# A change to a kernel

A Trainium2 kernel in raw Bass. Each change is traced through the code before it is run; then its result is given, and at the end why.

## The inputs

From the reference program:

~~~python
D_MODEL = 2048
BATCH = 1
SEQ = 256
DEPTH = 1
GRID_W = 64
CTX_LEN = 256
MIX_WIDTH = D_MODEL
DA_HEADS = 8
DA_QK_DIM = 64
DA_V_DIM = 2 * DA_QK_DIM
DA_WIDTH = DA_HEADS * DA_V_DIM
NA_HEADS = 8
NA_HEAD_DIM = 128
NA_WIDTH = NA_HEADS * NA_HEAD_DIM
NA_WIN_ROWS = 8
NA_WIN_COLS = 16
Q_BLOCK = 128
ROPE_BASE = 10000.0
NORM_EPS = 1e-6
SUBLN_EPS = 1e-5
IN_COLS = 4 * DA_WIDTH + 4 * NA_WIDTH
NA_OFF = 4 * DA_WIDTH
CHUNK = 64
D_MIX = D_MODEL
D_CONV = D_MIX // 2
D_MLSTM = D_MIX - D_CONV
CONV_K = 3
M_HEADS = 8
M_HEAD_DIM = D_MLSTM // M_HEADS
D_IN = 3 * D_CONV + 4 * D_MLSTM + 2 * M_HEADS
PEER_HEADS = 8
N_KEYS = 128
N_EXPERTS = N_KEYS * N_KEYS
PEER_TOPK = 16
PEER_QDIM = 256
PEER_HALF = PEER_QDIM // 2
PEER_BLOCK = 128
ALPHA = (2 * DEPTH) ** 0.25
BETA = (8 * DEPTH) ** -0.25
LN_EPS = 1e-5
_drawn_inputs = setup_inputs
def setup_inputs(seed=0):
    out = dict(first_inputs(seed))
    for name, value in second_inputs(seed + 1).items():
        if name != "x":
            out[name + "_2"] = value
    return out
def setup_inputs(seed=0):
    import zlib
    import numpy as np
    out = dict(_drawn_inputs(seed))
    spreads = {}
    factors = {'norm_g': 8.0,
     'b_mod': 3.572,
     'lam_q1': 8.0,
     'lam_k1': 8.0,
     'lam_q2': 3.851,
     'lam_k2': 8.0,
     'subln_g': 8.0,
     'rpb': 8.0,
     'ln_in_b_2': 4.67,
     'conv_b_2': 8.0,
     'mh_norm_g_2': 5.159,
     'ln1_b_2': 5.065,
     'ln2_b_2': 5.616}
    for name, (base, spread) in spreads.items():
        noise = np.random.default_rng([zlib.crc32(name.encode()), seed]).standard_normal(out[name].shape)
        drawn = base * np.exp(spread * noise) if base else spread * noise
        out[name] = __import__('jax').numpy.asarray(drawn.astype(out[name].dtype))
    for name, factor in factors.items():
        out[name] = (out[name] * factor).astype(out[name].dtype)
    return out
~~~

## The kernel

This version passes the check below. Parts that the changes do not touch are left out, as marked.

~~~python
import concourse.bass as bass
from concourse import mybir
from contextlib import ExitStack, contextmanager
T = 256
D = 2048
P = 128
KT = D // P
TT = T // P
WA = 1024
HEADS = 8
SLAB = 1024
LAMBDA_INIT = 0.2
MASKED = -1e30
# ... lines 14 to 20 stand in the diff
C_KEEP, C_ALL = 512, 1224
H_OFFSET = 212960
@contextmanager
def loop(eng, count, step=1):
    with eng.Fori(0, count // step) as i:
        yield i * step if step > 1 else i
def peer_block_kernel(nc, io):
    F, R = mybir.dt.float32, mybir.dt.float32r
# ... lines 29 to 32 left out
    ds = bass.ds
# ... lines 34 to 37 left out
    def sem(name):
        used.append(nc.alloc_semaphore(name=name))
        return used[-1]
# ... lines 41 to 51 left out
    with ctx:
        def keep(name, shape, dt=F):
            return ctx.enter_context(nc.sbuf_tensor(name, shape, dt))
        raw = keep("raw", [P, NRAW, SLAB])
# ... lines 56 to 58 left out
        hi_ready = lasting_sem("hi_ready")
        lo_ready = lasting_sem("lo_ready")
        multiplied = lasting_sem("multiplied")
# ... lines 62 to 64 left out
        def past(reg, n, scale=1):
            return n if reg is None else (reg if scale == 1 else reg * scale) + n
        def pairs(eng, before, body, items=2 * HEADS):
# ... lines 68 to 77 left out
        def raw_wait(eng, slab):
            reg, off = slab
            if reg is None:
                eng.wait_ge(raw_ready[off % NRAW], 16 * (off // NRAW + 1))
            else:
                eng.wait_ge(raw_ready[off % NRAW], reg * 4 + 16 * (off // NRAW + 1))
# ... lines 84 to 97 left out
        def round_slab(act, reg, m):
            raw_wait(act, (reg, m))
            for x, half in enumerate(HALVES):
                act.wait_ge(multiplied, halves(reg, m) + (x + 1))
                act.activation(w_hi[m % 2][:, half], raw[:, m % NRAW, half], ACT.Copy).then_inc(hi_ready, 1)
        def split_slab(dve, reg, m):
            for x, half in enumerate(HALVES):
                dve.wait_ge(hi_ready, halves(reg, m) + (x + 1))
                dve.tensor_tensor(w_lo[m % 2][:, half], raw[:, m % NRAW, half], w_hi[m % 2][:, half].bitcast(F),
                                  ALU.subtract).then_inc(lo_ready, 1)
# ... lines 108 to 133 left out
        PS = ctx.enter_context(nc.psum_tensor("PS", [P, 8, 512], F))
        cst = keep("cst", [P, C_KEEP])
        ident = cst[:, C_IDENT:C_IDENT + P]
# ... lines 137 to 149 left out
        def chain(eng, name):
# ... lines 151 to 155 left out
                eng.wait_ge(chains[name][0], chains[name][1])
# ... lines 157 to 163 stand in the diff
        src_in2 = lambda n: io["w_in2_s"][n]
        src_out2 = lambda n: io["w_out2_s"][n]
# ... lines 166 to 169 left out
        src_v_end = lambda n: v_view[N_V - 4 + (0, 2, 1, 3)[n - (N_V - 4)]]
# ... lines 171 to 177 stand in the diff
        BANKS = (0, 1, 2, 3)
# ... lines 179 to 276 left out
        def finish_piece(dve, hz, n, par, par_in, made):
# ... lines 278 to 282 left out
            piece = hz[:, t, c * 512:(c + 1) * 512]
# ... lines 284 to 289 stand in the diff
            def buf(name, shape, dt=F, where=first):
                return where.enter_context(nc.sbuf_tensor(name, shape, dt))
            csta = buf("csta", [P, C_ALL - C_KEEP])
            perm = csta[:, C_PERM - C_KEEP:C_PERM - C_KEEP + P]
# ... lines 294 to 300 stand in the diff
            lam = buf("lam", [P, 8])
            o_at = nc.sbuf_base
            o_a = buf("o_a", [P, TT, WA])
# ... lines 304 to 390 left out
                        def square(t):
                            act.wait_ge(x_in[t], 16)
                            if t:
                                act.wait_ge(sq, t)
                            act.activation(junk[:, :], xs[:, t, :], ACT.Square, accum_out=ms[:, t, 0:1]).then_inc(sq, 1)
# ... lines 396 to 591 left out
            def project(half_name, q_sb, k_sb, v_sb, g_sb, rope, nxt, ph, more_loads):
# ... lines 593 to 595 left out
                acc_free, copied, permuted, perm_free, mean, root = (
                    sem(f"{x}_{n}") for x in ("acc_free", "copied", "permuted", "perm_free", "mean", "root"))
# ... lines 598 to 606 stand in the diff
                        load_slabs(sp, src, base[n], NRAW, N_WIN_A)
                        load_slabs(sp, nxt[0], nxt[1], 0, NRAW)
# ... lines 609 to 614 stand in the diff
                        act.sem_inc(acc_free, 2)
                        for part, dst, width in ((0, q_sb, T), (1, k_sb, 2 * T)):
                            m1 = m0 + 16 * part
                            with loop(act, HEADS, 2) as j:
                                for u in range(2):
# ... lines 620 to 628 left out
                                    act.activation(staged[:, u, :], PS[:, u, 0:T], ACT.Copy).then_inc(acc_free, 1)
                        for part, dst, nt in ((2, v_sb, 4), (3, g_sb, 2)):
# ... lines 631 to 643 stand in the diff
                                wait_multiplied(act, None, m1 + 8)
# ... lines 645 to 649 left out
                    def _(dve):
                        if rope:
# ... lines 652 to 682 stand in the diff
                            m1 = m0 + 16 * part
                            with loop(pe, HEADS, 2) as j:
                                for u in range(2):
                                    pe.wait_ge(acc_free, j + (8 * part + u + 1))
# ... lines 687 to 692 left out
                        for part, nt in ((2, 4), (3, 2)):
                            for c in range(2):
                                m1 = m0 + 16 * part + 8 * c
                                if part == 2 and c == 1:
                                    pe.wait_ge(acc_free, 18)
                                    if rope:
                                        pe.wait_ge(perm_free, 18)
                                if part == 3:
                                    pe.wait_ge(copied, c + 1)
# ... lines 702 to 731 stand in the diff
                pr = [buf(f"pr_a{i}", [P, 2, 512], F, ph) for i in range(2)]
                at_ = buf("at_a", [P, 2, 512], F, ph)
# ... lines 734 to 751 stand in the diff
                        pool.dma_start(sub_g[:, :], bcast(io["subln_g"])).then_inc(sub_g_in, 16)
                        def stage_head(reg, n):
                            pool.tensor_copy(qs[:, n % 2, :], q_sb[:, past(reg, n), :])
                            pool.tensor_copy(ks[:, n % 2, :], k_sb[:, past(reg, n), :]).then_inc(head_in, 1)
# ... lines 756 to 763 left out
                    def _(pe):
                        def score(reg, e):
# ... lines 766 to 769 left out
                            if e >= 2:
                                pe.wait_ge(exps, past(reg, 2 * (e - 2) + 2, 4))
                            q, k = (q_sb, k_sb) if first_head else (qs, ks)
                            for i in range(2):
                                r = slice(64 * i, 64 * i + 64)
# ... lines 775 to 806 stand in the diff
                            t = e % 2
                            dve.wait_ge(scores, past(reg, e + 1, 2))
                            dve.tensor_reduce(sm[:, t, 0:2], PS[:, 2 * t:2 * t + 2, :], X, ALU.max).then_inc(mx, 1)
                            dve.wait_ge(mx, past(reg, e + 1, 2))
                            dve.tensor_scalar(sm[:, t, 2:4], sm[:, t, 0:2], -0.125, None, ALU.mult).then_inc(nm, 1)
# ... lines 812 to 840 stand in the diff
                        def exponentials(reg, e):
                            t = e % 2
                            act.wait_ge(nm, past(reg, e + 1, 2))
# ... lines 844 to 864 stand in the diff
                        exponentials(None, 1)
                        act.sem_inc(o_squared, 1)
                        for e in range(2):
                            item(None, e)
                        with loop(act, HEADS - 2, 2) as h:
                            for e in range(2, 6):
# ... lines 871 to 879 stand in the diff
                                for i, x in enumerate(("sc_b", "at_b", "atT_b")))
                sm = buf("sm_b", [P, 2, 4], F, ph)
                names = ("head_in", "scores", "biased", "mx", "exps", "recips", "attnT", "attnT_sb", "pv", "o_out")
# ... lines 883 to 896 stand in the diff
                        def stage_head(reg, n):
                            pool.tensor_copy(qs[:, n % 2, :], q_sb[:, past(reg, n), :]).then_inc(head_in, 1)
                        pool.sem_inc(head_in, 1)
# ... lines 900 to 905 left out
                    def _(pe):
                        def score(reg, e):
# ... lines 908 to 913 left out
                            q = q_sb if first_head else qs
                            pe.matmul(PS[:, t, :], q[:, w, t * P:(t + 1) * P], k_sb[:, past(reg, e // 2), :],
# ... lines 916 to 926 stand in the diff
                            for c in range(4):
                                last = pe.transpose(PS[:, 4 + t, c * P:(c + 1) * P], at_[:, t, c * P:(c + 1) * P], ident)
# ... lines 929 to 936 stand in the diff
                                head = e // 2 * P
                                feats = slice(head, head + P) if reg is None else ds(reg * P + head, P)
# ... lines 939 to 943 left out
                    def _(dve):
                        def add_bias(reg, e):
# ... lines 946 to 951 left out
                            dve.tensor_reduce(sm[:, t, 0:1], sc[:, t, :], X, ALU.max, negate=True).then_inc(mx, 1)
# ... lines 953 to 968 stand in the diff
                        def exponential(reg, e):
                            t = e % 2
# ... lines 971 to 994 stand in the diff
                    k_sb = buf(f"k_{n}", [P, HEADS, 2 * T], F, ph)
                    v_sb = buf(f"v_{n}", [P, 4, WA], F, ph)
# ... lines 997 to 1001 left out
                    def more_loads(pool):
                        if n == "b":
# ... lines 1004 to 1013 left out
                            for c in range(16):
                                pool.dma_start(g_blank[:, c, :], h_buf[:, 1, :]).then_inc(g_blanked, 16)
# ... lines 1016 to 1022 stand in the diff
                        if n == "a":
                            attend_a(q_sb, k_sb, v_sb, g_sb, ph2)
# ... lines 1025 to 1027 left out
            with ExitStack() as ph:
                oc_hi = buf("oc_hi", [P, KT, T], R, ph)
                oc_lo = buf("oc_lo", [P, KT, T], R, ph)
                final_g = buf("final_g_b", [P, D], F, ph)
                xb = buf("xb", [P, TT, D], F, ph)
# ... lines 1033 to 1040 stand in the diff
                m0 = base["out"]
                with stage() as blk:
                    @blk.sync
                    def _(sp):
                        load_slabs(sp, src_out, base["out"], NRAW, N_OUT)
                        load_slabs(sp, src_in2, base["in2"], 0, NRAW)
                    @blk.gpsimd
                    def _(pool):
                        clear_last_stage(pool)
                        pool.dma_start(xb[:, :, :], x_tok).then_inc(xin, 16)
                        pool.dma_start(final_g[:, :], bcast(io["final_g"])).then_inc(xin, 16)
                        pool.dma_start(lnc[:, :, :].rearrange("p a b -> p (a b)"), io["ln_cols"]).then_inc(xin, 16)
                        pool.wait_ge(g_blanked, 256)
                        pool.memset(msq[:, :, 4:5], 1e-6 * D).then_inc(padded, 1)
                    @blk.tensor
                    def _(pe):
# ... lines 1057 to 1069 left out
                        for c in range(4):
# ... lines 1071 to 1073 left out
                            for g in range(8 if c < 3 else 6):
                                if c == 0:
                                    pe.wait_ge(cp, g + 1)
# ... lines 1077 to 1089 stand in the diff
                        def turned(b):
# ... lines 1091 to 1095 left out
                        def square(c, t, before):
                            act.wait_ge(resid, before + t + 1)
                            act.wait_ge(squared, before + t)
                            act.activation(junk[:, :], xb[:, t, c * 512:(c + 1) * 512], ACT.Square,
                                           accum_out=msq[:, t, c:c + 1]).then_inc(squared, 1)
# ... lines 1101 to 1104 left out
                        for i in range(N_OUT - 1):
# ... lines 1106 to 1115 stand in the diff
                        square(3, 0, 6)
                        round_slab(act, None, m0 + N_OUT)
# ... lines 1118 to 1126 left out
                    def _(dve):
# ... lines 1128 to 1147 left out
                        def weigh(c, tiles):
                            cs = slice(c * 512, (c + 1) * 512)
                            for t in tiles:
                                i = dve.tensor_tensor(h_buf[:, t, cs], xb[:, t, cs], final_g[:, cs], ALU.mult)
                            step(i)
# ... lines 1153 to 1157 left out
                        for i in range(N_OUT - 1):
# ... lines 1159 to 1163 left out
                                turned(i + 4)
# ... lines 1165 to 1179 stand in the diff
                                gate(c, tiles)
                                dve.sem_inc(gated, 1)
# ... lines 1182 to 1231 left out
        mh_g = buf2("mh_g", [P, WA])
# ... lines 1233 to 1262 left out
        m0 = base["in2"]
# ... lines 1264 to 1270 left out
            def _(sp):
                load_slabs(sp, src_in2, base["in2"], NRAW, N_WIN2)
                load_slabs(sp, src_out2, base["out2"], 0, NRAW)
                load_slabs(sp, src_out2, base["out2"], NRAW, N_OUT2)
                load_slabs(sp, src_wq, base["wq"], 0, NRAW)
# ... lines 1276 to 1599 left out
                def weigh(e):
                    w = e % 2
                    dve.wait_ge(exps, e + 1)
                    if e >= 2:
                        dve.wait_ge(nums, e - 1)
                    dve.scalar_tensor_tensor(ss[:, w, :, :].rearrange("p b t -> p (b t)"), PS[:, w, 0:3 * P], scale,
                                             ee[:, w, :, :].rearrange("p b t -> p (b t)"), ALU.mult, ALU.mult).then_inc(wts, 1)
# ... lines 1607 to 1706 left out
        GB = 2
# ... lines 1708 to 1729 left out
        with ExitStack() as ph:
# ... lines 1731 to 1778 left out
            with stage() as blk:
# ... lines 1780 to 2009 left out
                def _(dve):
# ... lines 2011 to 2042 left out
                    def square(t, half):
                        return eq[:, t, half, :].rearrange("p (k a) -> p k a", k=TOPK)
# ... lines 2045 to 2169 left out
                    for t in range(TT):
                        for x, cols in enumerate(OUT_PARTS):
# ... lines 2172 to 2179 left out
                            dve.scalar_tensor_tensor(hb[:, t, cols], hb[:, t, cols], mv[:, t, 4:5], par[1][:, cols],
# ... lines 2181 to 2187 stand in the diff
    c = np.zeros((P, C_ALL), np.float32)
    p = np.arange(P)
# ... lines 2190 to 2207 left out
def feature_slabs(w):
    import numpy as np
    n = w.shape[1] // P
    return np.ascontiguousarray(w.reshape(2, 8, P, n, P).transpose(3, 0, 2, 1, 4)).reshape(2 * n, P, SLAB)
def token_slabs(w):
    import numpy as np
    n = w.shape[1] // 512
    return np.ascontiguousarray(w.reshape(8, 2, P, n, 512).transpose(3, 0, 2, 1, 4)).reshape(8 * n, P, SLAB)
def cols(v):
    return v.reshape(-1, P).T
def lay_out(i):
# ... lines 2219 to 2222 left out
    half = lambda o: np.concatenate([feature_slabs(w_in[:, o:o + 2 * WA]), token_slabs(w_in[:, o + 2 * WA:o + 4 * WA])])
    w_mod = i["w_mod"][0]
    shift_w, scale_w = token_slabs(w_mod[:, 0:D]), feature_slabs(w_mod[:, D:2 * D])
    mixed = np.stack([scale_w[0:24], shift_w[8:32]], axis=1).reshape(48, P, SLAB)
    out2 = token_slabs(i["w_out_2"][0]).reshape(4, 8, P, SLAB)
    conv = feature_slabs(w2[:, 0:3 * WA]).reshape(3, 8, 2, P, SLAB).transpose(1, 0, 2, 3, 4).reshape(48, P, SLAB)
    return {
        "x": i["x"][0], "ctx": i["ctx"][0],
        "c_cols": np.stack([cols(i["c"][0]), cols(i["c_ctx"])], axis=2),
# ... lines 2232 to 2241 stand in the diff
        "w_gate_cols": w2[:, 7 * WA:].reshape(KT, P, 16).transpose(1, 0, 2).reshape(P, KT * 16),
        "b_gate": i["b_gate_2"], "mh_g": i["mh_norm_g_2"],
# ... lines 2244 to 2257 left out
    arrays, io = {}, {}
# ... lines 2259 to 2261 left out
        io[name] = nc.dram_tensor(f"in_{name}", a.shape, mybir.dt.from_np(a.dtype), kind="ExternalInput").ap()
# ... lines 2263 to 2266 left out
~~~

## The check

Each version is built for the chip and then run in the instruction-level simulator with its race detector on. The run must end, and the outputs must be finite and agree with the reference within bounds. A version can fail by a data race, a semaphore race, a deadlock, NaN or inf, wrong values, a read of memory that it has not written, or a refusal by the build. The simulator fills memory that was never written with NaN and refuses most reads of bytes that still belong to an earlier tile.

## Change 1, to the kernel above

~~~diff
--- before.py
+++ after.py
@@ -14,7 +14,7 @@
 ALPHA = 2 ** 0.25
 N_KEYS = 128
 TOPK = 16
-N_MOD, N_WIN_A, N_GATE, N_WIN_B, N_OUT, N_WIN2, N_OUT2, N_WQ, N_U, N_V = 64, 64, 16, 64, 32, 112, 32, 32, 256, 256
+N_MOD, N_WIN_A, N_GATE, N_WIN_B, N_OUT, N_WIN2, N_OUT2, N_WQ, N_U, N_V = 64, 64, 32, 64, 32, 112, 32, 32, 256, 256
 NRAW = 4
 C_IDENT, C_ONES, C_TRI, C_IOTA = 0, 128, 256, 384
 C_PERM, C_COS, C_SIN, C_NAMASK, C_EYE8 = 512, 640, 896, 1152, 1216
@@ -157,7 +157,6 @@
             return step
         src_mod = lambda n: io["w_mod_s"][n]
         src_gate = lambda n: io["w_gate_s"][n]
-        src_gate_b = lambda n: io["w_gate_s"][n + N_GATE]
         src_a = lambda n: io["w_in_a"][n]
         src_b = lambda n: io["w_in_b"][n]
         src_out = lambda n: io["w_out_s"][n]
@@ -171,7 +170,7 @@
         OUT_PARTS = [slice(0, 1024), slice(1024, 1536), slice(1536, 2048)]
         base = {}
         at = 0
-        for name, n in (("mod", N_MOD), ("a", N_WIN_A), ("gate", N_GATE), ("b", N_WIN_B), ("gate_b", N_GATE), ("out", N_OUT), ("in2", N_WIN2),
+        for name, n in (("mod", N_MOD), ("a", N_WIN_A), ("b", N_WIN_B), ("out", N_OUT), ("in2", N_WIN2),
                         ("out2", N_OUT2), ("wq", N_WQ), ("u", N_U), ("v", N_V)):
             base[name] = at
             at += n
@@ -284,6 +283,8 @@
             dve.tensor_tensor(piece, piece, par[x][:, c * 512:(c + 1) * 512], (ALU.mult, ALU.add)[x]).then_inc(made, 1)
         h_buf = nc.alloc_sbuf_tensor_at("h_buf", [P, TT, D], F, offset=H_OFFSET)
         stats = keep("stats", [P, TT, 4, 6])
+        gate_sum = h_buf[:, 0, :]
+        gate_raw = h_buf[:, 1, :].rearrange("p (n c) -> p n c", n=2)
         mv = keep("mv", [P, TT, 8])
         lnc = keep("lnc", [P, 4, KT])
         with ExitStack() as first:
@@ -294,7 +295,6 @@
             cos_t = csta[:, C_COS - C_KEEP:C_COS - C_KEEP + T]
             sin_t = csta[:, C_SIN - C_KEEP:C_SIN - C_KEEP + T]
             na_mask = csta[:, C_NAMASK - C_KEEP:C_NAMASK - C_KEEP + 64]
-            gateT = buf("gateT", [P, KT])
             csilu = buf("csilu", [P, KT, 2])
             cc = nc.alloc_sbuf_tensor_at("cc", [P, KT, 2, P // 2], F, offset=H_OFFSET)
             bm = buf("bm", [P, 48 + KT])
@@ -598,9 +598,10 @@
                 if rope:
                     staged = buf(f"staged_{n}", [P, 2, T], F, ph)
                     roped = buf(f"roped_{n}", [P, 2, 2, T], F, ph)
+                    gate_zero, gate_bias, gate_added = (sem(x) for x in ("gate_zero", "gate_bias", "gate_added"))
+                    gate_landed = [sem(f"gate_landed{i}") for i in range(2)]
                 else:
-                    diag = o_b[:, 0, 0:512].rearrange("p (b c) -> p b c", b=4)
-                    diag_made, gate_mm, gate_out = (sem(x) for x in ("diag_made", "gate_mm", "gate_out"))
+                    gate_mm, gate_out = (sem(x) for x in ("gate_mm", "gate_out"))
                 with stage() as blk:
                     @blk.sync
                     def _(sp):
@@ -609,6 +610,14 @@
                     @blk.gpsimd
                     def _(pool):
                         clear_last_stage(pool)
+                        if rope:
+                            pool.memset(gate_sum, 0.0).then_inc(gate_zero, 1)
+                            pool.wait_ge(gate_zero, 1)
+                            pool.dma_start(gate_sum[0:1, :], io["gate_bias"]).then_inc(gate_bias, 16)
+                            for i in range(N_GATE):
+                                if i >= 2:
+                                    pool.wait_ge(gate_added, i)
+                                pool.dma_start(gate_raw[:, i % 2, :], src_gate(i)).then_inc(gate_landed[i % 2], 16)
                         more_loads(pool)
                     @blk.scalar
                     def _(act):
@@ -631,13 +640,12 @@
                             for c in range(2):
                                 m1 = m0 + 16 * part + 8 * c
                                 for g in range(8):
-                                    if m1 + g + 1 < m0 + N_WIN_A:
-                                        round_slab(act, None, m1 + g + 1)
+                                    round_slab(act, None, m1 + g + 1)
                                     if n == "b" and (part, c, g) == (2, 0, 2):
                                         act.wait_ge(mean, 1)
                                         act.activation(ss[:, 0, :, :], ss[:, 1, :, :], ACT.Sqrt).then_inc(root, 1)
                                     gq = (8 * c + g) // 2 - 1
-                                    if n == "b" and part == 3 and g % 2 == 0 and 0 <= gq < 2:
+                                    if n == "b" and part == 3 and g % 2 == 0 and 0 <= gq < 4:
                                         act.wait_ge(gate_mm, gq + 1)
                                         act.activation(gate_b[:, gq * 512:(gq + 1) * 512], PS[:, 6 + gq % 2, :], ACT.Copy)\
                                            .then_inc(gate_out, 1)
@@ -652,31 +660,45 @@
                             dve.sem_inc(perm_free, 2)
                         step = chain(dve, f"dve_{n}")
                         rotated = sem(f"rotated_{n}")
-                        for part, dst in ((0, q_sb), (1, k_sb)):
+                        def gate_piece(i):
+                            k, half = i // 2, i % 2
+                            if i == 0:
+                                dve.wait_ge(gate_bias, 16)
+                            else:
+                                dve.wait_ge(gate_added, i)
+                            dve.wait_ge(gate_landed[i % 2], 16 * (i // 2 + 1))
+                            at = gate_sum[:, half * SLAB:(half + 1) * SLAB]
+                            dve.scalar_tensor_tensor(at, gate_raw[:, i % 2, :], csilu[:, k, 0:1], at, ALU.mult, ALU.add)\
+                               .then_inc(gate_added, 1)
+                        def two_heads(reg, j, part, dst):
                             m1 = m0 + 16 * part
+                            for s in range(4):
+                                split_slab(dve, None if reg is None else reg * 2, m1 + 2 * j + s + 1)
+                                if rope and part == 1:
+                                    gate_piece(2 * j + s)
+                            for u in range(2 if rope else 0):
+                                dve.wait_ge(permuted, past(reg, j + 8 * part + u + 1))
+                                dve.tensor_tensor(roped[:, u, 0, :], staged[:, u, :], cos_t, ALU.mult)
+                                dve.tensor_tensor(roped[:, u, 1, :], PS[:, 2 + u, 0:T], sin_t, ALU.mult).then_inc(rotated, 1)
+                                dve.wait_ge(rotated, past(reg, j + 8 * part + u + 1))
+                                dve.tensor_tensor(dst[:, past(reg, j + u), 0:T], roped[:, u, 0, :], roped[:, u, 1, :], ALU.add)\
+                                   .then_inc(perm_free, 1)
+                        with loop(dve, HEADS, 2) as j:
+                            two_heads(j, 0, 0, q_sb)
+                        if rope:
+                            for j in range(0, HEADS, 2):
+                                two_heads(None, j, 1, k_sb)
+                        else:
                             with loop(dve, HEADS, 2) as j:
-                                for s in range(4):
-                                    split_slab(dve, j * 2, m1 + s + 1)
-                                for u in range(2 if rope else 0):
-                                    dve.wait_ge(permuted, j + (8 * part + u + 1))
-                                    dve.tensor_tensor(roped[:, u, 0, :], staged[:, u, :], cos_t, ALU.mult)
-                                    dve.tensor_tensor(roped[:, u, 1, :], PS[:, 2 + u, 0:T], sin_t, ALU.mult).then_inc(rotated, 1)
-                                    dve.wait_ge(rotated, j + (8 * part + u + 1))
-                                    dve.tensor_tensor(dst[:, j + u, 0:T], roped[:, u, 0, :], roped[:, u, 1, :], ALU.add)\
-                                       .then_inc(perm_free, 1)
-                        for g in range(31):
+                                two_heads(j, 0, 1, k_sb)
+                        for g in range(32):
                             split_slab(dve, None, m0 + 32 + g + 1)
+                            if rope and 16 + g < N_GATE:
+                                gate_piece(16 + g)
                             if n == "b":
                                 if g < 2 * HEADS:
                                     mask_bias(dve, g)
                                 weigh_a(dve, step, g, mean, root)
-                                if 16 <= g < 20 and g % 2 == 0:
-                                    gq = (g - 16) // 2
-                                    if gq:
-                                        dve.wait_ge(gate_mm, gq)
-                                    for b in range(4):
-                                        i = dve.tensor_scalar(diag[:, b, :], ident, gateT[:, 4 * gq + b:4 * gq + b + 1], None, ALU.mult)
-                                    i.then_inc(diag_made, 1)
                     @blk.tensor
                     def _(pe):
                         for part, cols in ((0, slice(0, T)), (1, slice(0, 2 * T))):
@@ -702,30 +724,12 @@
                                 b0 = 4 * ((c + 1) % 2)
                                 for g in range(8):
                                     token_slab(pe, [PS[:, b0 + t, :] for t in range(nt)], None, m1 + g, g, x_hi, x_lo)
-                                    if n == "b" and (part, c) == (3, 0) and g % 2 and g < 4:
+                                    if n == "b" and (part, c) == (3, 0) and g % 2:
                                         gq = g // 2
-                                        pe.wait_ge(diag_made, gq + 1)
-                                        for b in range(4):
-                                            last = pe.matmul(PS[:, 6 + gq % 2, b * P:(b + 1) * P], cst[:, C_ONES:C_ONES + P], diag[:, b, :],
-                                                             start=True, stop=True)
-                                        last.then_inc(gate_mm, 1)
-            def gate_slab(pe, reg, s, g0, bank, gate_read):
-                n, half = s // 2, s % 2
-                if half == 0:
-                    pe.wait_ge(gate_read, past(reg, n + 1))
-                raw_wait(pe, (None if reg is None else reg * 2, g0 + s))
-                for j in range(8):
-                    last = pe.matmul(PS[:, bank(n), 0:P], raw[:, (g0 + s) % NRAW, j * P:(j + 1) * P],
-                                     cc[:, 8 * half + j, :, :].rearrange("p w c -> p (w c)"),
-                                     start=(half == 0 and j == 0), stop=(half == 1 and j == 7))
-                last.then_inc(lo_ready, 2)
-            def gate_column(dve, reg, n, g0, k0, bank, gate_read):
-                dve.wait_ge(lo_ready, past(reg, 2 * g0 + 4 * n + 4, 4))
-                k = k0 + n
-                at = slice(k, k + 1) if reg is None else ds(reg + k, 1)
-                dve.tensor_tensor(gateT[:, at], PS[:, bank(n), 0:1],
-                                  bm[:, 32 + k:33 + k] if reg is None else bm[:, ds(reg + (32 + k), 1)],
-                                  ALU.add).then_inc(gate_read, 1)
+                                        if gq >= 2:
+                                            pe.wait_ge(gate_out, gq - 1)
+                                        pe.matmul(PS[:, 6 + gq % 2, :], cst[:, C_ONES:C_ONES + P],
+                                                  gate_sum[:, gq * 512:(gq + 1) * 512], start=True, stop=True).then_inc(gate_mm, 1)
             def attend_a(q_sb, k_sb, v_sb, g_sb, ph):
                 qs = buf("qs_a", [P, 2, T], F, ph)
                 ks = buf("ks_a", [P, 2, 2 * T], F, ph)
@@ -734,18 +738,12 @@
                 atT = buf("atT_a", [P, 2, 512], F, ph)
                 sm = buf("sm_a", [P, 2, 12], F, ph)
                 junk = buf("junk_a", [P, P], F, ph)
-                names = ("head_in", "scores", "mx", "nm", "exps", "recips", "recl", "p1s", "attn", "attnT", "attnT_sb",
+                rc = buf("rc_a", [P, 4, 2], F, ph)
+                names = ("head_in", "scores", "mx", "nm", "exps", "recips", "recl", "attn", "attnT", "attnT_sb",
                          "pv", "o_out", "o_squared", "sub_g_in")
-                (head_in, scores, mx, nm, exps, recips, recl, p1s, attn, attnT, attnT_sb, pv, o_out, o_squared, sub_g_in) = (
+                (head_in, scores, mx, nm, exps, recips, recl, attn, attnT, attnT_sb, pv, o_out, o_squared, sub_g_in) = (
                     sem("a_" + x) for x in names)
-                g0 = base["gate"]
-                gate_read = sem("a_gate_read")
-                bank = lambda n: 5 + 2 * (n % 2)
                 with stage() as blk:
-                    @blk.sync
-                    def _(sp):
-                        load_slabs(sp, src_gate, base["gate"], NRAW, N_GATE)
-                        load_slabs(sp, src_b, base["b"], 0, NRAW)
                     @blk.gpsimd
                     def _(pool):
                         clear_last_stage(pool)
@@ -775,32 +773,39 @@
                                 last = pe.matmul(PS[:, 2 * t + i, :], q[r, w, t * P:(t + 1) * P], k[r, w, :],
                                                  start=True, stop=True)
                             last.then_inc(scores, 1)
-                        def start():
-                            pe.sem_inc(o_out, 2)
-                            pe.sem_inc(multiplied, 2 * N_GATE)
-                            score(None, 0)
-                            score(None, 1)
-                            pe.sem_inc(gate_read, 2)
-                            gate_slab(pe, None, 0, g0, bank, gate_read)
-                        def item(reg, e):
+                        def turn(reg, e):
                             t = e % 2
-                            if reg is not None or e + 2 < 2 * HEADS:
-                                score(reg, e + 2)
                             pe.wait_ge(attn, past(reg, e + 1, 2))
                             for c in range(4):
-                                last = pe.transpose(PS[:, 4, c * P:(c + 1) * P], at_[:, t, c * P:(c + 1) * P], ident)
+                                last = pe.transpose(PS[:, 4 + t, c * P:(c + 1) * P], at_[:, t, c * P:(c + 1) * P], ident)
                             last.then_inc(attnT, 1)
-                            if reg is not None or e + 1 < 2 * HEADS:
-                                gate_slab(pe, reg, e + 1, g0, bank, gate_read)
+                        def product(reg, e):
+                            t = e % 2
                             pe.wait_ge(attnT_sb, past(reg, e + 1, 2))
-                            pe.wait_ge(o_out, past(reg, e + 2, 2))
+                            pe.wait_ge(o_out, past(reg, e + 1, 2))
                             for c in range(4):
                                 head = e // 2 * P
                                 feats = slice(head, head + P) if reg is None else ds(reg * P + head, P)
-                                last = pe.matmul(PS[:, 6, 0:P], atT[:, t, c * P:(c + 1) * P], v_sb[:, c, feats],
+                                last = pe.matmul(PS[:, 6 + t, 0:P], atT[:, t, c * P:(c + 1) * P], v_sb[:, c, feats],
                                                  start=(c == 0), stop=(c == 3))
                             last.then_inc(pv, 1)
-                        pairs(pe, start, item)
+                        def item(reg, e):
+                            if reg is not None or e + 2 < 2 * HEADS:
+                                score(reg, e + 2)
+                            if e:
+                                product(reg, e - 1)
+                            turn(reg, e)
+                        pe.sem_inc(o_out, 2)
+                        score(None, 0)
+                        score(None, 1)
+                        for e in range(2):
+                            item(None, e)
+                        with loop(pe, HEADS - 2, 2) as h:
+                            for e in range(2, 6):
+                                item(h, e)
+                        for e in range(2 * HEADS - 2, 2 * HEADS):
+                            item(None, e)
+                        product(None, 2 * HEADS - 1)
                     @blk.vector
                     def _(dve):
                         def maxima(reg, e):
@@ -812,29 +817,37 @@
                         def weigh(reg, e):
                             t = e % 2
                             dve.wait_ge(exps, past(reg, 2 * e + 2, 4))
-                            dve.reciprocal(sm[:, t, 6:8], sm[:, t, 4:6]).then_inc(recips, 1)
+                            dve.reciprocal(rc[:, e % 4, :], sm[:, t, 4:6]).then_inc(recips, 1)
                             dve.wait_ge(recips, past(reg, e + 1, 2))
-                            dve.tensor_tensor(sm[:, t, 8:9], sm[:, t, 7:8], lam[:, 7:8], ALU.mult).then_inc(recl, 1)
+                            dve.scalar_tensor_tensor(sm[:, t, 8:9], rc[:, e % 4, 1:2], lam[:, 7:8], sm[:, t, 4:5],
+                                                     ALU.mult, ALU.mult).then_inc(recl, 1)
                             dve.wait_ge(recl, past(reg, e + 1, 2))
-                            dve.tensor_scalar(pr[t][:, 1, :], pr[t][:, 1, :], sm[:, t, 8:9], None, ALU.mult).then_inc(p1s, 1)
-                            dve.wait_ge(p1s, past(reg, e + 1, 2))
-                            dve.scalar_tensor_tensor(at_[:, t, :], pr[t][:, 0, :], sm[:, t, 6:7], pr[t][:, 1, :],
+                            dve.scalar_tensor_tensor(at_[:, t, :], pr[t][:, 1, :], sm[:, t, 8:9], pr[t][:, 0, :],
                                                      ALU.mult, ALU.add).then_inc(attn, 1)
+                        def head_out(reg, e):
+                            t = e % 2
+                            dve.wait_ge(pv, past(reg, e + 1, 2))
+                            head = e // 2 * P
+                            feats = slice(head, head + P) if reg is None else ds(reg * P + head, P)
+                            dve.tensor_scalar(o_a[:, t, feats], PS[:, 6 + t, 0:P], rc[:, e % 4, 0:1], None, ALU.mult).then_inc(o_out, 1)
                         def item(reg, e):
                             if reg is not None or e + 2 < 2 * HEADS:
                                 maxima(reg, e + 2)
+                            if e:
+                                head_out(reg, e - 1)
                             if reg is not None or e + 1 < 2 * HEADS:
                                 weigh(reg, e + 1)
-                            if e % 2 == 0:
-                                gate_column(dve, reg, e // 2, g0, 0, bank, gate_read)
-                        def start():
-                            maxima(None, 0)
-                            maxima(None, 1)
-                            weigh(None, 0)
-                        pairs(dve, start, item)
-                        dve.wait_ge(o_squared, 1 + 2 * HEADS)
-                        dve.wait_ge(o_out, 2 + 2 * HEADS)
-                        split_slab(dve, None, base["b"])
+                        maxima(None, 0)
+                        maxima(None, 1)
+                        weigh(None, 0)
+                        for e in range(2):
+                            item(None, e)
+                        with loop(dve, HEADS - 2, 2) as h:
+                            for e in range(2, 6):
+                                item(h, e)
+                        for e in range(2 * HEADS - 2, 2 * HEADS):
+                            item(None, e)
+                        head_out(None, 2 * HEADS - 1)
                     @blk.scalar
                     def _(act):
                         act.preload_act_table(ACT.Exp)
@@ -844,21 +857,20 @@
                             for i in range(2):
                                 act.activation(pr[t][:, i, :], PS[:, 2 * t + i, :], ACT.Exp, bias=sm[:, t, 2 + i:3 + i],
                                                scale=0.125, accum_out=sm[:, t, 4 + i:5 + i]).then_inc(exps, 1)
-                        def head_out(reg, e):
+                        def square(reg, e):
                             t = e % 2
-                            act.wait_ge(pv, past(reg, e + 1, 2))
+                            act.wait_ge(o_out, past(reg, e + 3, 2))
                             head = e // 2 * P
                             feats = slice(head, head + P) if reg is None else ds(reg * P + head, P)
                             act.wait_ge(o_squared, past(reg, e + 1, 2))
-                            act.activation(junk[:, :], PS[:, 6, 0:P], ACT.Square,
+                            act.activation(junk[:, :], o_a[:, t, feats], ACT.Square,
                                            accum_out=ss[:, 0, past(reg, e // 2), t:t + 1]).then_inc(o_squared, 1)
-                            act.activation(o_a[:, t, feats], PS[:, 6, 0:P], ACT.Copy).then_inc(o_out, 1)
                         def item(reg, e):
                             t = e % 2
-                            if e:
-                                head_out(reg, e - 1)
+                            if e >= 2:
+                                square(reg, e - 2)
                             act.wait_ge(attnT, past(reg, e + 1, 2))
-                            act.activation(atT[:, t, :], PS[:, 4, :], ACT.Copy).then_inc(attnT_sb, 1)
+                            act.activation(atT[:, t, :], PS[:, 4 + t, :], ACT.Copy).then_inc(attnT_sb, 1)
                             if reg is not None or e + 2 < 2 * HEADS:
                                 exponentials(reg, e + 2)
                         exponentials(None, 0)
@@ -871,9 +883,8 @@
                                 item(h, e)
                         for e in range(2 * HEADS - 2, 2 * HEADS):
                             item(None, e)
-                        head_out(None, 2 * HEADS - 1)
-                        act.sem_inc(hi_ready, 2 * N_GATE)
-                        round_slab(act, None, base["b"])
+                        square(None, 2 * HEADS - 2)
+                        square(None, 2 * HEADS - 1)
             def attend_b(q_sb, k_sb, v_sb, g_sb, bias, ph):
                 qs = nc.alloc_sbuf_tensor_at("qs_b", [P, 2, T], F, offset=x_at)
                 sc, at_, atT = (nc.alloc_sbuf_tensor_at(x, [P, 2, 512], F, offset=x_at + (2 * i + 1) * 2048)
@@ -883,14 +894,7 @@
                 head_in, scores, biased, mx, exps, recips, attnT, attnT_sb, pv, o_out = (
                     sem("b_" + x) for x in names)
                 scale = float(P) ** -0.5
-                g0 = base["gate_b"]
-                gate_read = sem("b_gate_read")
-                bank = lambda n: 2 + n % 2
                 with stage() as blk:
-                    @blk.sync
-                    def _(sp):
-                        load_slabs(sp, src_gate_b, base["gate_b"], NRAW, N_GATE)
-                        load_slabs(sp, src_out, base["out"], 0, NRAW)
                     @blk.gpsimd
                     def _(pool):
                         clear_last_stage(pool)
@@ -916,11 +920,8 @@
                                       start=True, stop=True).then_inc(scores, 1)
                         def start():
                             pe.sem_inc(o_out, 2)
-                            pe.sem_inc(multiplied, 2 * N_GATE)
                             score(None, 0)
                             score(None, 1)
-                            pe.sem_inc(gate_read, 2)
-                            gate_slab(pe, None, 0, g0, bank, gate_read)
                         def item(reg, e):
                             t = e % 2
                             pe.wait_ge(exps, past(reg, e + 1, 2))
@@ -929,8 +930,6 @@
                             last.then_inc(attnT, 1)
                             if reg is not None or e + 2 < 2 * HEADS:
                                 score(reg, e + 2)
-                            if reg is not None or e + 1 < 2 * HEADS:
-                                gate_slab(pe, reg, e + 1, g0, bank, gate_read)
                             pe.wait_ge(attnT_sb, past(reg, e + 1, 2))
                             pe.wait_ge(o_out, past(reg, e + 1, 2))
                             for c in range(4):
@@ -953,16 +952,14 @@
                         def item(reg, e):
                             t = e % 2
                             dve.wait_ge(exps, past(reg, e + 1, 2))
+                            dve.wait_ge(o_out, past(reg, e + 1, 2))
                             dve.reciprocal(sm[:, t, 2:3], sm[:, t, 1:2]).then_inc(recips, 1)
                             if reg is not None or e + 2 < 2 * HEADS:
                                 add_bias(reg, e + 2)
-                            if e % 2 == 0:
-                                gate_column(dve, reg, e // 2, g0, HEADS, bank, gate_read)
                         def start():
                             add_bias(None, 0)
                             add_bias(None, 1)
                         pairs(dve, start, item)
-                        split_slab(dve, None, base["out"])
                     @blk.scalar
                     def _(act):
                         act.preload_act_table(ACT.Exp)
@@ -971,24 +968,31 @@
                             act.wait_ge(mx, past(reg, e + 1, 2))
                             act.activation(at_[:, t, :], sc[:, t, :], ACT.Exp, bias=sm[:, t, 0:1],
                                            accum_out=sm[:, t, 1:2]).then_inc(exps, 1)
-                        def item(reg, e):
+                        def head_out(reg, e):
                             t = e % 2
-                            act.wait_ge(attnT, past(reg, e + 1, 2))
-                            act.activation(atT[:, t, :], PS[:, 4 + t, :], ACT.Copy).then_inc(attnT_sb, 1)
                             act.wait_ge(pv, past(reg, e + 1, 2))
                             act.wait_ge(recips, past(reg, e + 1, 2))
                             head = e // 2 * P
                             feats = slice(head, head + P) if reg is None else ds(reg * P + head, P)
                             act.activation(o_b[:, t, feats], PS[:, 6 + t, 0:P], ACT.Copy,
                                            scale=sm[:, t, 2:3]).then_inc(o_out, 1)
-                            if reg is not None or e + 2 < 2 * HEADS:
-                                exponential(reg, e + 2)
-                        def start():
-                            exponential(None, 0)
-                            exponential(None, 1)
-                        pairs(act, start, item)
-                        act.sem_inc(hi_ready, 2 * N_GATE)
-                        round_slab(act, None, base["out"])
+                        def item(reg, e):
+                            t = e % 2
+                            act.wait_ge(attnT, past(reg, e + 1, 2))
+                            act.activation(atT[:, t, :], PS[:, 4 + t, :], ACT.Copy).then_inc(attnT_sb, 1)
+                            if e:
+                                head_out(reg, e - 1)
+                            if reg is not None or e + 1 < 2 * HEADS:
+                                exponential(reg, e + 1)
+                        exponential(None, 0)
+                        for e in range(2):
+                            item(None, e)
+                        with loop(act, HEADS - 2, 2) as h:
+                            for e in range(2, 6):
+                                item(h, e)
+                        for e in range(2 * HEADS - 2, 2 * HEADS):
+                            item(None, e)
+                        head_out(None, 2 * HEADS - 1)
             for n in ("a", "b"):
                 with ExitStack() as ph:
                     q_sb = buf(f"q_{n}", [P, HEADS, T], F, ph)
@@ -1016,7 +1020,7 @@
                     g_late = g_sb
                     if n == "b":
                         gate_b = buf("gate_b", [P, D], F, ph)
-                    nxt = (src_gate, base["gate"]) if n == "a" else (src_gate_b, base["gate_b"])
+                    nxt = (src_b, base["b"]) if n == "a" else (src_out, base["out"])
                     with ExitStack() as ph2:
                         project(n, q_sb, k_sb, v_sb, g_sb, n == "a", nxt, ph2, more_loads)
                     with ExitStack() as ph2:
@@ -1033,8 +1037,6 @@
                 tmp = buf("tmp1", [P, TT, 512], F, ph)
                 junk = buf("junk1", [P, 512], F, ph)
                 msq = buf("msq", [P, TT, 5], F, ph)
-                diag = buf("diag1", [P, 4, P], F, ph)
-                diag_made, gate_mm, gate_out = (sem(x + "_1") for x in ("diag_made", "gate_mm", "gate_out"))
                 tr, rnd, cp, ob_gated, xin, gated, resid, squared, asked, given, weighted, scaled, first_tile, padded = (
                     sem(x + "_1") for x in ("tr", "rnd", "cp", "ob_gated", "xin", "gated", "resid",
                                             "squared", "asked", "given", "weighted", "scaled", "first_tile", "padded"))
@@ -1077,13 +1079,6 @@
                                 token_slab(pe, outs, None, m0 + 8 * c + g, g, oc_hi, oc_lo)
                                 if c == 0 and g < 4:
                                     turn(g + 4)
-                                if c == 1 and g in (1, 3):
-                                    gq = g // 2
-                                    pe.wait_ge(diag_made, gq + 1)
-                                    for b in range(4):
-                                        last = pe.matmul(PS[:, gq, b * P:(b + 1) * P], cst[:, C_ONES:C_ONES + P], diag[:, b, :],
-                                                         start=True, stop=True)
-                                    last.then_inc(gate_mm, 1)
                         last_pair(pe, outs, m0 + 30, oc_hi, oc_lo, first_tile)
                     @blk.scalar
                     def _(act):
@@ -1106,10 +1101,6 @@
                             round_slab(act, None, m0 + i + 1)
                             if i < 4:
                                 turned(i + 4)
-                            if i in (10, 13):
-                                gq = (i - 10) // 3
-                                act.wait_ge(gate_mm, gq + 1)
-                                act.activation(gate_b[:, (gq + 2) * 512:(gq + 3) * 512], PS[:, gq, :], ACT.Copy).then_inc(gate_out, 1)
                             if i >= 8 and i % 8 == 4:
                                 for t in range(TT):
                                     square(i // 8 - 1, t, 2 * (i // 8 - 1))
@@ -1165,15 +1156,6 @@
                             if i == 7:
                                 dve.wait_ge(xin, 48)
                                 dve.wait_ge(padded, 1)
-                            if i in (5, 11):
-                                gq = (i - 5) // 6
-                                if gq:
-                                    dve.wait_ge(gate_mm, gq)
-                                for b in range(4):
-                                    x = dve.tensor_scalar(diag[:, b, :], ident, gateT[:, 8 + 4 * gq + b:9 + 4 * gq + b], None, ALU.mult)
-                                x.then_inc(diag_made, 1)
-                            if i == 16:
-                                dve.wait_ge(gate_out, 2)
                             c = i // 8 - 1
                             if c >= 0 and i % 8 == 1:
                                 wait_multiplied(dve, None, m0 + 8 * c + 8)
@@ -2181,7 +2163,7 @@
                                                      ALU.mult, ALU.add).then_inc(ready, 1)
         top.close()
 NAMES = ["x", "ctx", "c_cols", "consts", "mod_cols", "lam_in", "w_mod_s", "w_gate_s", "w_in_a", "w_in_b", "rpb_e", "subln_g",
-         "w_out_s", "final_g", "ln_in_g", "ln_in_b", "w_in2_s", "conv_cols", "w_gate_cols", "b_gate", "mh_g", "w_out2_s",
+         "w_out_s", "gate_bias", "final_g", "ln_in_g", "ln_in_b", "w_in2_s", "conv_cols", "w_gate_cols", "b_gate", "mh_g", "w_out2_s",
          "ln_cols", "ln1_g", "ln1_b", "wq_s", "keys", "u_s", "v", "ln2_g", "ln2_b"]
 def constants():
     import numpy as np
@@ -2232,10 +2214,10 @@
         "consts": constants(),
         "mod_cols": np.concatenate([cols(i["b_mod"][0]), cols(i["norm_g"][0])], axis=1),
         "lam_in": np.concatenate([i["lam_q1"][0], i["lam_k1"][0], i["lam_q2"][0], i["lam_k2"][0]])[None],
-        "w_mod_s": np.concatenate([shift_w[0:8], mixed, scale_w[24:32]]), "w_gate_s": feature_slabs(w_mod[:, 2 * D:3 * D]),
+        "w_mod_s": np.concatenate([shift_w[0:8], mixed, scale_w[24:32]]), "w_gate_s": w_mod[:, 2 * D:3 * D].reshape(KT, P, 2, SLAB).transpose(0, 2, 1, 3).reshape(2 * KT, P, SLAB),
         "w_in_a": half(0), "w_in_b": half(4 * WA),
         "rpb_e": rpb_e, "subln_g": i["subln_g"],
-        "w_out_s": token_slabs(i["w_out"][0]),
+        "w_out_s": token_slabs(i["w_out"][0]), "gate_bias": i["b_mod"][0][None, 2 * D:3 * D],
         "final_g": i["final_g"][None], "ln_in_g": i["ln_in_g_2"][None], "ln_in_b": i["ln_in_b_2"][None],
         "w_in2_s": np.concatenate([feature_slabs(w2[:, 3 * WA:5 * WA]), token_slabs(w2[:, 5 * WA:7 * WA]), conv]),
         "conv_cols": np.concatenate([cols(i["conv_w_2"][0, n]) for n in range(3)] + [cols(i["conv_b_2"][0])], axis=1),
~~~

### Trace

1. Diff, in order.
- N_GATE goes from 16 to 32, `src_gate_b` goes, and `base` loses "gate" and "gate_b".
- `gate_sum` is h_buf row 0 and `gate_raw` is row 1 as [P,2,1024]. `gateT` (64 bytes) goes.
- project: new semaphores gate_zero, gate_bias, gate_added, gate_landed[2]; Pool memset and DMAs; ACT rounds every slab and copies four gate pieces; DVE gets `gate_piece`, `two_heads` and 32 splits; PE multiplies ones by `gate_sum` into banks 6 and 7.
- `gate_slab` and `gate_column` go.
- attend_a: no slabs, `rc` [P,4,2], banks 4+t and 6+t, head_out moves to DVE, square reads o_a.
- attend_b: no slabs, a DVE wait on o_out, ACT skewed by one item.
- `nxt` is now src_b or src_out. The out stage loses its gate work. The host gets a new w_gate_s layout and "gate_bias".

2. Slab counters. Do the removed increments still balance? The old attend stages bumped multiplied, hi_ready and lo_ready by 2 per gate slab, and `base` held those slabs. Both are gone. The bases become mod 0, a 64, b 128, out 192, in2 224, all multiples of 4, so `% NRAW` and `% 2` slots agree. The last project round is m0+48+8+7+1 = m0+64, and the last split is m0+32+31+1 = m0+64. For "a" that is base["b"], for "b" base["out"]. SP loads it through `load_slabs(sp, nxt[0], nxt[1], 0, NRAW)`. The out stage rounds from m0+1 on, so slab m0 is neither missed nor done twice. Balanced.

3. `weigh_a(dve, step, g, mean, root)` is now also called with g = 31. Its body is left out, so what it does there stays open.

4. Memory under the gate. h_buf row 0 is 2048*4 = 8192 bytes at H_OFFSET. cc is 16*2*64*4 = 8192 bytes at the same place. Does anything still read cc when Pool clears row 0? Its only printed late readers, `gate_slab`, are removed, and the remaining uses precede this stage. Row 1 is the source for g_blank in project "b" (`if n == "b"`); the last gate_raw read is in project "a". The line that zeroes row 1 is left out.

5. Pool and DVE handshake. The memset increments gate_zero, Pool waits on it, then the bias DMA lands in `gate_sum[0:1, :]`, and piece 0 waits `gate_bias, 16`. Piece 1 touches the other half but follows that wait on the DVE queue. DMA 2 waits gate_added 2, so pieces 0 and 1 are done; slot 0 was piece 0's. DMA 31 waits 31. Piece i waits gate_landed[i%2] >= 16*(i//2+1), with one semaphore per slot, and the next DMA on a slot is issued only after its piece was consumed. That fits the Trainium skill's DMA page, which asks for one semaphore per in-flight slot. Pieces: 2*j+s gives 0..15 for j = 0,2,4,6; 16+g gives 16..31. No piece needs a later DMA, so no cycle. more_loads comes afterwards, but its visible body serves only "b".

6. Values. w_gate_s is reshaped to (KT,P,2,SLAB) and transposed to (k, half, p, col), so slab i is k = i//2, half = i%2, as `gate_piece` takes them. csilu[:, k, 0:1] is the c column, [P,1], fp32. Row 0 carries the bias once, and ones.T @ gate_sum adds over the partitions once. The bias slice 2*D:3*D is the one the old bm[:, 32+k] held. "gate_bias" is in both NAMES and the dict.

7. Could `two_heads` shift an index? Part 0 with reg j gives j*2+m1+s+1 as before. Static part 1 gives m1+2*j+s+1 and permuted j+8+u+1; dst index j+u. Part 1 for "b" keeps the register form. Same numbers.

8. Gate matmuls in project "b". In part 3, c = 0, accumulators are banks 4 and 5, so 6 and 7 are free once `pe.wait_ge(copied, c + 1)` has passed for part 2, c = 0. Pieces follow g = 1,3,5,7. ACT copies at (c,g) = (0,2),(0,4),(0,6),(1,0), gq 0..3. PE piece 2 waits gate_out 1, piece 3 waits 2. ACT rounds slab m1+3 before copying piece 0, so PE can proceed, and each copy wait needs only the earlier slab. At c = 1 PE uses banks 0 and 1 while ACT reads bank 7. No collision, and gate_b is complete before the out stage, so its removed gate_out wait has nothing left to guard.

9. attend_a, possible cycle? Item e:
- PE: score(e+2), product(e-1), turn(e).
- DVE: maxima(e+2), head_out(e-1), weigh(e+1).
- ACT: square(e-2), copy(e), exponentials(e+2).
product(e-1) needs copy(e-1), from ACT item e-1. head_out(e-1) needs product(e-1), in PE item e. weigh(e+1) needs exponentials(e+1), in ACT item e-1. turn(e) needs weigh(e), DVE item e-1. square(e-2) needs head_out(e-2), DVE item e-1. exponentials(e+2) needs maxima(e+2), which needs score(e+2), at the head of PE item e. Every arrow points back or forward within one item without closing. Trips: items 0,1; h = 0,2,4 cover 2..13; 14,15; the tail does 15 on PE and DVE, and squares 14,15.

10. attend_a reuse.
- Bank 6+t: product(e) waits o_out e+1; 2 initial plus head_out(0..e-2) is e+1. Exact. PE's sem_inc of 2 precedes any pv, hence any DVE increment.
- square(e) waits e+3 = 2+(e+1), so o_a is written.
- Bank 4+t: turn(e) follows product(e-1), which waited attnT_sb e, so copy(e-2) is done.
- atT: copy(e) follows square(e-2), hence product(e-2).
- sm[:, t, 4:6]: exponentials(e+2) waits nm e+3, issued after weigh(e) passed its recl wait, which covers the new read of sm[:, t, 4:5].
- rc slot e%4: read in item e+1, rewritten by weigh(e+4) in item e+3. The loop advances four items, so e%4 is constant per unrolled position.
- pr and at_: exponentials(e+2) follows attnT(e).

11. attend_a arithmetic: (p0 + p1*(lam*s0/s1))/s0 = p0/s0 + lam*p1/s1, as before. head_out reads one PSUM tensor with an SBUF pointer scalar, and the two-input forms start at partition 0. The removed DVE waits on o_squared and o_out preceded a split that is gone too; later readers sit in the next stage.

12. attend_b. `dve.wait_ge(o_out, e+1)` means head_out(e-2) has read sm[:, t, 2:3] before the reciprocal rewrites it. exponential(e+1) overwrites sm slot 1 and at_ of e-1; head_out(e-1) waited recips e just before, and attnT(e-1) was waited earlier. Cycle? DVE item e needs exponential(e) and head_out(e-2), both in ACT item e-1, which needs attnT(e-1), pv(e-2), recips(e-2) and mx(e). add_bias(e) sits in DVE item e-2. All earlier. Copy(e) into atT follows head_out(e-2), hence pv(e-2). Closes.

13. Leftover names: gateT, diag, gate_read, p1s and src_gate_b have no printed user. Space: minus 64, minus 2048 for diag1, plus 32 for rc. Small.

14. Weighing: no fault met in the printed lines. The riskiest new access is gate_sum over cc's bytes; the removal of `gate_slab` and the gate_zero and gate_bias waits close it. What stays open is weigh_a at g = 31 and hidden users of row 1. The forecast is a pass.

Verdict before the run: it passes the check (chance of passing: 82 in 100).

### Result

The version passed the check. It also gave the right result on a Trainium2 chip.

## Why change 1 passed

A near version failed with a data race:

~~~text
RaceCondition: Single-core race (core 0)
WRITE(sm_a) without proper synchronization with prior op READ(sm_a) which is DVE instruction #392, but this WRITE is only synchronized with DVE instructions through #390.
Prior Instruction I-3633 : DVE TensorScalarPtr wait:S[a_pv]>=1 out=[dt.float32@o_a_set:[[2048, 128], [1, 128]]] in=[dt.float32@PS_set+3072:[[4096, 128], [1, 128]], dt.float32@sm_a_set+6:[[24, 128], [1, 1]]] op0=AluOpType.mult reverse0=False op1=AluOpType.bypass reverse1=False apply_transpose=False is_tensor_scalar_addr=False is_scalar_tensor_tensor=False is_tensor_tensor_scan=False negate_second_output=False  update:S[a_o_out]++1
[cut]
~~~

From that version to this one:

~~~diff
--- before.py
+++ after.py
@@ -739,4 +739,5 @@
                 sm = buf("sm_a", [P, 2, 12], F, ph)
                 junk = buf("junk_a", [P, P], F, ph)
+                rc = buf("rc_a", [P, 4, 2], F, ph)
                 names = ("head_in", "scores", "mx", "nm", "exps", "recips", "recl", "attn", "attnT", "attnT_sb",
                          "pv", "o_out", "o_squared", "sub_g_in")
@@ -817,7 +818,7 @@
                             t = e % 2
                             dve.wait_ge(exps, past(reg, 2 * e + 2, 4))
-                            dve.reciprocal(sm[:, t, 6:8], sm[:, t, 4:6]).then_inc(recips, 1)
+                            dve.reciprocal(rc[:, e % 4, :], sm[:, t, 4:6]).then_inc(recips, 1)
                             dve.wait_ge(recips, past(reg, e + 1, 2))
-                            dve.scalar_tensor_tensor(sm[:, t, 8:9], sm[:, t, 7:8], lam[:, 7:8], sm[:, t, 4:5],
+                            dve.scalar_tensor_tensor(sm[:, t, 8:9], rc[:, e % 4, 1:2], lam[:, 7:8], sm[:, t, 4:5],
                                                      ALU.mult, ALU.mult).then_inc(recl, 1)
                             dve.wait_ge(recl, past(reg, e + 1, 2))
@@ -829,5 +830,5 @@
                             head = e // 2 * P
                             feats = slice(head, head + P) if reg is None else ds(reg * P + head, P)
-                            dve.tensor_scalar(o_a[:, t, feats], PS[:, 6 + t, 0:P], sm[:, t, 6:7], None, ALU.mult).then_inc(o_out, 1)
+                            dve.tensor_scalar(o_a[:, t, feats], PS[:, 6 + t, 0:P], rc[:, e % 4, 0:1], None, ALU.mult).then_inc(o_out, 1)
                         def item(reg, e):
                             if reg is not None or e + 2 < 2 * HEADS:
~~~

The riskiest reuse is the reciprocal that DVE `head_out` now reads late. In `item`, `head_out(reg, e - 1)` is directly followed by `weigh(reg, e + 1)`, and e-1 and e+1 share t.

In the near version `weigh` wrote `sm[:, t, 6:8]` while `head_out` read `sm[:, t, 6:7]`. The message shows the pair's read: wait `S[a_pv]>=1`, `sm_a_set+6`, so head 0, slot 0. The write is likely the reciprocal of `weigh(2)`, which overwrites that cell; the message does not print it. DVE was synchronized only through #390, and the read was #392. By the message, program order on DVE does not order the pair; a wait or an explicit drain must.

Here `rc[:, e % 4, :]` is rewritten only by `weigh(e+4)`. That waits for `exps` 2(e+4)+2, from `exponentials(e+4)` in ACT item e+2. That item starts with `square(e)`, whose `act.wait_ge(o_out, past(reg, e + 3, 2))` counts 2 initial plus e+1 head outputs, so `head_out(e)` has completed. Three slots would lack this chain, since `exponentials(e+3)` follows only `square(e-1)`; whether they would race is not run, because `weigh(e+2)` also waits on `recips` and `recl` increments of instructions that DVE issues after `head_out(e)`. `sm[:, t, 8:9]` stays safe because `exponentials(e+2)` follows the transpose of `at_`, which follows `attn`. Whether the near version errs on a chip is not run.

The trace in hindsight. The forecast was right. Step 10 met the deciding access. Its closing on rc, "read in item e+1, rewritten by weigh(e+4) in item e+3", is true but gives issue distance only. It omits the completion chain: `o_out` e+3, `square(e)`, `exponentials(e+4)`, `exps`, `weigh(e+4)`. Steps 9 and 10 name the `o_out` wait in `square` and the items it sits in, but never join them to rc. The step 14 choice of gate_sum as riskiest missed the place where the near version broke. Steps 3 and 4 leave `weigh_a` at g = 31 and the line that zeroes row 1 to left-out code; the result settles both for this check.

To carry over. When a change makes a DVE instruction read a rotating slot late, just before a DVE write to the same ring, trace a semaphore chain from that read's own increment, or from that of a later DVE compute instruction, to the write that reuses the slot, or find an explicit drain between them; the number of items between them is not enough.
